# A change to a kernel

A Trainium2 kernel in Tile. Each change is traced through the code before it is run; then its result is given, and at the end why.

## The inputs

From the reference program:

~~~python
D_MODEL = 1024
BATCH = 1
SEQ = 1024
DEPTH = 1
DEC_BATCH = 8
DEC_SEQ = 4
PAST_LEN = 8192
PAGE_SIZE = 128
N_META = 16
D_MIX = 2 * D_MODEL
D_CONV_GRP = D_MODEL
D_SSM = D_MIX - D_CONV_GRP
SSM_HEAD_DIM = 64
SSM_HEADS = D_SSM // SSM_HEAD_DIM
SSM_GROUPS = 2
SSM_STATE = 128
SSM_CONV = 4
CHUNK = 128
CONF_KERNEL = 31
FFN_KERNEL = 3
D_FF = 2816
GN = SSM_GROUPS * SSM_STATE
XBC_DIM = D_SSM + 2 * GN
OFF_Z = 2 * D_CONV_GRP
OFF_XBC = OFF_Z + D_SSM
OFF_DT = OFF_XBC + XBC_DIM
IN_PROJ_DIM = OFF_DT + SSM_HEADS
EPS = 1e-5
kernel_name = "hymba_conformer_ssd_convffn_step"
_first_inputs = setup_inputs
_narrow_inputs = setup_inputs
~~~

The reference program's inputs, by name, type and shape:

~~~text
x_prompt: float32 [1, 1024, 1024]
x_sample: float32 [8, 4, 1024]
state_conf_conv: float32 [1, 8, 30, 1024]
state_xbc_conv: float32 [1, 8, 3, 1536]
state_ssm: float32 [1, 8, 16, 64, 128]
state_ffn_conv: float32 [1, 8, 2, 5632]
meta_tokens: float32 [16, 1024]
norm_mix_g: float32 [1, 1024]
w_in: float32 [1, 1024, 4624]
conf_conv_w: float32 [1, 31, 1024]
conf_conv_b: float32 [1, 1024]
conf_ln_g: float32 [1, 1024]
conf_ln_b: float32 [1, 1024]
ssm_conv_w: float32 [1, 4, 1536]
ssm_conv_b: float32 [1, 1536]
dt_bias: float32 [1, 16]
a_log: float32 [1, 16]
d_skip: float32 [1, 16]
ssm_norm_g: float32 [1, 1024]
w_out: float32 [1, 2048, 1024]
norm_ffn_g: float32 [1, 1024]
w_up: float32 [1, 1024, 5632]
ffn_conv_w: float32 [1, 3, 5632]
ffn_conv_b: float32 [1, 5632]
w_down: float32 [1, 2816, 1024]
norm_final_g: float32 [1024]
~~~

## The kernel

This version passes the check below. Parts that the changes do not touch are left out, as marked.

~~~python
from contextlib import ExitStack, contextmanager
import concourse.bass as bass
import concourse.tile as tile
from concourse import mybir
from concourse._compat import with_exitstack
F = mybir.dt.float32
R = mybir.dt.float32r
AF = mybir.ActivationFunctionType
ALU = mybir.AluOpType
AX = mybir.AxisListType
PSUM = bass.MemoryType.PSUM
P = 128
D = 1024
T = 1072
NP = 1040
NS = 32
NB = 8
KD = 8
FF = 2816
KF = 22
CH = [(0, 358), (358, 358), (716, 356)]
TT = [(128 * j, 128) for j in range(8)] + [(1024, 48)]
EPS = 1e-5
CW = 31
NH = 16
URGENT = 1
CND = 1
F0 = 12
CHO = [(F0, 354), (F0 + 354, 354), (F0 + 708, 352)]
HALF = [(F0, 266), (F0 + 532, 264)]
CG = [(0, 352), (352, 352), (704, 352)]
CHB = 3
XB = 6
HRB = 3
FZB = 1
CRB = 1
# ... lines 37 to 46 left out
XO = 2
CONV = 1_000_000
CVP = 1_000_000
LNP = None
XP = 500
PMM, PBK, PSM = 2, 4, 2
ORDER = ("p0 p1 z1 z0 x10 p2 x8 x0 x2 p3 p4 x6 z2 p5 x3 dt x7 x1 z3 s0 s0 s0 p6 s0 s0 s0 p7 x5 x4 x11 x9 s0 q0 s0 z4 z7 z6 l l z5 l l l h s1 s1 c0 r0 s1 q1 s1 s1 s0 c2 s1 c3 s1 s1 c4 s1 s0 c5 s1 c6 y0 y1 r1 c7")
@with_exitstack
def hybrid_kernel(ctx: ExitStack, tc: tile.TileContext, a: dict, outs: list):
    nc = tc.nc
# ... lines 57 to 59 left out
    def prio(p):
        old = tc.cur_priority
        tc.cur_priority = p
        yield
        tc.cur_priority = old
    const = ctx.enter_context(tc.tile_pool(name="const", bufs=1))
    wp = ctx.enter_context(tc.tile_pool(name="wp", bufs=2))
    qa = ctx.enter_context(tc.tile_pool(name="qa", bufs=4))
    qb = ctx.enter_context(tc.tile_pool(name="qb", bufs=2))
    dram = ctx.enter_context(tc.tile_pool(name="dram", bufs=1, space=bass.MemoryType.DRAM))
    ps_mm = ctx.enter_context(tc.tile_pool(name="ps_mm", bufs=PMM, space=PSUM))
    ps_bk = ctx.enter_context(tc.tile_pool(name="ps_bk", bufs=PBK, space=PSUM))
    ps_sm = ctx.enter_context(tc.tile_pool(name="ps_sm", bufs=PSM, space=PSUM))
    h_d = dram.tile([D, T], F, name="h_d")
    ob_d = dram.tile([D, T], F, name="ob_d")
    h2_d = dram.tile([D, T], F, name="h2_d")
    g0_d = dram.tile([FF, 528], F, name="g0_d")
    g1_d = dram.tile([FF, 528], F, name="g1_d")
    x_d = dram.tile([1536, T], F, name="x_d")
    y_d = dram.tile([D, T], F, name="y_d")
    z_d = dram.tile([D, T], F, name="z_d")
    acs_d = dram.tile([160, P], F, name="acs_d")
    e_d = dram.tile([160, P], F, name="e_d")
    def fmv(d):
        return d.rearrange("(k p) t -> p k t", p=P)
    def quad(nm, dt, pool=None):
        return (pool or qa).tile([P, 4, T], dt, tag="Q", name=nm)
    def chunk_tile(nm):
        return chp.tile([P, 358], F, tag="ch", name=nm)
    def bank(nm):
        return ps_bk.tile([P, 512], F, tag="bk", name=nm)
    def mm_bank(nm):
        return ps_mm.tile([P, 512], F, tag="mm", name=nm)
    def small(nm):
        return ps_sm.tile([P, 512], F, tag="sm", name=nm)
    def eo(t):
        return t.rearrange("p (m two) -> p two m", two=2)
    def h8(t):
        return t.rearrange("p (h c) -> p h c", c=64)
    def v4(t):
        return t.rearrange("p (k c) -> p k c", c=P)
    ident = const.tile([P, P], F, name="ident")
# ... lines 102 to 104 left out
    tri = const.tile([P, P], F, name="tri")
# ... lines 106 to 108 left out
    ones = const.tile([P, P], F, name="ones")
    nc.gpsimd.memset(ones, 1.0)
    ones_d = const.tile([P, 1], F, name="ones_d")
    nc.gpsimd.memset(ones_d, 1.0 / D)
    ones_g = const.tile([P, 1], F, name="ones_g")
    nc.gpsimd.memset(ones_g, 1.0 / 512)
    bones = const.tile([P, P], F, name="bones")
# ... lines 116 to 122 left out
    btri = const.tile([P, P], F, name="btri")
    nc.gpsimd.tensor_tensor(btri, bones, tri, op=ALU.mult)
    bsel = const.tile([3 * NS, NB], F, name="bsel")
    for r in range(3):
        nc.gpsimd.tensor_copy(bsel[NS * r:NS * r + NS], bones[:NS, 0:NS:4])
    mhalf = const.tile([P, 1], F, name="mhalf")
    nc.gpsimd.memset(mhalf, -0.5)
    def rsqrt(dst, src, n, w=1):
        nc.vector.tensor_scalar(dst, src, EPS, None, op0=ALU.add)
        nc.gpsimd.tensor_tensor(dst, dst, mhalf[:n].to_broadcast([n, w]), op=ALU.pow)
    i16 = const.tile([32, NH], F, name="i16")
    nc.gpsimd.tensor_tensor(i16, ident[:32, 0:16], ident[:32, 16:32], op=ALU.add)
    confv = const.tile([P, KD, 36], F, name="confv")
    xbcv = const.tile([P, 12, 29], F, name="xbcv")
    fsum = const.tile([P, KD, 17], F, name="fsum")
    dbc = const.tile([P, KD], F, name="dbc")
    dsrc = a["d_skip"][0].rearrange("(j two) -> two j", two=2)
    dtb = const.tile([P, NH], F, name="dtb")
    exp_a = const.tile([P, NH], F, name="exp_a")
    dts = const.tile([P, 10, NH], F, name="dts")
    dss = const.tile([P, 10, NH], F, name="dss")
    acs = const.tile([P, 10, NH], F, name="acs")
    cdt = const.tile([P, 10, NH], F, name="cdt")
    last = {}
    def chain(ins):
        ins = ins.ins
        if ins.engine in last:
            tc.add_manual_dep(ins, last[ins.engine].name,
                              mybir.DependencyInfo(mybir.DependencyClass.NoSync, mybir.DependencyReason.DATA),
                              reason="order of the start")
        last[ins.engine] = ins
    def load_raw(src, kk, place=None):
        raw = wp.tile([P, KD, P], F, tag="wr", name="wr") if place is None else \
            place.rearrange("p (k c) -> p k c", c=P)
        nc.sync.dma_start(raw[:, :kk, :], src.rearrange("(k p) c -> p k c", p=P))
        return raw
    def split_w(raw, kk):
        hi = wp.tile([P, KD, P], R, tag="wh", name="wh")
        lo = wp.tile([P, KD, P], R, tag="wl", name="wl")
        chain(nc.scalar.copy(hi[:, :kk, :], raw[:, :kk, :]))
        chain(nc.vector.tensor_tensor(lo[:, :kk, :], raw[:, :kk, :], hi[:, :kk, :].bitcast(F), op=ALU.subtract))
        return hi, lo
    def load_w(src, kk):
        raw = load_raw(src, kk)
        hi = wp.tile([P, KD, P], R, tag="wh", name="wh")
        lo = wp.tile([P, KD, P], R, tag="wl", name="wl")
        with prio(URGENT):
            nc.scalar.copy(hi[:, :kk, :], raw[:, :kk, :])
            nc.vector.tensor_tensor(lo[:, :kk, :], raw[:, :kk, :], hi[:, :kk, :].bitcast(F), op=ALU.subtract)
        return hi, lo
    def products(w, kk, mh, ml, ci, chained=False, order=None, tick=None, ch=CH):
        hi, lo = w
        c0, n = ch[ci]
        ps = mm_bank("mm")
        for j, k in enumerate(order or range(kk)):
            xh, xl = mh(k)[:, c0:c0 + n], ml(k)[:, c0:c0 + n]
            mm = [nc.tensor.matmul(ps[:, :n], hi[:, k, :], xh, start=(j == 0), stop=False),
                  nc.tensor.matmul(ps[:, :n], hi[:, k, :], xl, start=False, stop=False),
                  nc.tensor.matmul(ps[:, :n], lo[:, k, :], xh, start=False, stop=(j == kk - 1))]
            if chained and j == 0:
                chain(mm[0])
            if chained and j == kk - 1:
                chain(mm[2])
            if tick:
                tick(mm)
        return ps
    def gemm(w, kk, mh, ml, evac, chunks=(0, 1, 2), ch=CH, **kw):
        for ci in chunks:
            evac(ci, *ch[ci], products(w, kk, mh, ml, ci, ch=ch, **kw))
# ... lines 192 to 196 left out
    chp = sc.enter_context(tc.tile_pool(name="chp", bufs=CHB))
    pc = sc.enter_context(tc.tile_pool(name="pc", bufs=1))
    uh, ul = qk(u_hi), qk(u_lo)
    def gate(sgs):
        def ev(ci, c0, n, ps):
            sg = chunk_tile("sg")
            with prio(URGENT):
                nc.scalar.activation(sg[:, :n], ps[:, :n], AF.Tanh, scale=0.5)
            sgs.append(sg)
        return ev
    def glu(i, sgs, gs):
        gb = planes(i)
        def ev(ci, c0, n, ps):
            sg = sgs[ci]
            with prio(URGENT):
                n0 = min(n, NP - c0)
                nc.vector.scalar_tensor_tensor(gb[:, :, 15 + c0 // 2:15 + (c0 + n0) // 2], eo(sg[:, :n0]), 1.0,
                                               eo(ps[:, :n0]), op0=ALU.add, op1=ALU.mult)
                if n0 < n:
                    nc.vector.scalar_tensor_tensor(
                        gs[:, :, 30:34], sg[:, n0:n].rearrange("p (b t) -> p b t", t=4), 1.0,
                        ps[:, n0:n].rearrange("p (b t) -> p b t", t=4), op0=ALU.add, op1=ALU.mult)
        return ev
    def planes(i):
        return gq[i // 4][:, i % 4, :].rearrange("p (two m) -> p two m", two=2)
    with ExitStack() as s0:
        with tc.using_default_side("right"):
            p0 = s0.enter_context(tc.tile_pool(name="p0", bufs=1))
        xp, xs_, mt = a["x_prompt"][0], a["x_sample"].rearrange("b t d -> (b t) d"), a["meta_tokens"]
        xts = {}
        GR = [(0, 384), (384, 384), (768, 304)]
        def load_x(j):
            c0 = TT[j][0]
            xt = xts[j] = p0.tile([P, D], F, tag="xt", name="xt", bufs=XB)
            if j == 0:
                nc.sync.dma_start(xt[0:16, :], mt)
                nc.sync.dma_start(xt[16:P, :], xp[0:112, :])
            elif j < 8:
                nc.sync.dma_start(xt, xp[c0 - 16:c0 + 112, :])
            else:
                nc.sync.dma_start(xt[0:16, :], xp[1008:1024, :])
                nc.sync.dma_start(xt[16:48, :], xs_)
# ... lines 239 to 243 left out
        g8 = p0.tile([KD, P], F, name="g8")
        gt = p0.tile([P, KD], F, name="gt")
        dg = p0.tile([P, 3, P], F, name="dg")
        xT = [p0.tile([P, KD, 384], F, tag="xT", name="xT", bufs=2) for _ in range(3)]
        rt = [p0.tile([P, 3], F, name=f"rt{g}") for g in range(3)]
        prs = {}
        def square(j):
            n, g = TT[j][1], j // 3
            if j % 3 == 0:
                nc.gpsimd.memset(rt[g], 1.0)
            chain(nc.scalar.activation(junk[:n], xts[j][:n], AF.Square, scale=1.0 / 32,
                                       accum_out=rt[g][:n, j % 3:j % 3 + 1]))
        def turn(j):
            (c0, n), g = TT[j], j // 3
            o = c0 - GR[g][0]
            for q in range(2):
                px = bank("px")
                for k in range(4):
                    kk = 4 * q + k
                    chain(nc.tensor.transpose(px[:, k * P:k * P + n], xts[j][:n, kk * P:(kk + 1) * P], ident[:n, :n]))
                chain(nc.scalar.copy(xT[g][:, 4 * q:4 * q + 4, o:o + n], v4(px)[:, :, :n]))
        def rstd(g):
            chain(nc.vector.tensor_scalar(rt[g], rt[g], EPS, None, op0=ALU.add))
            nc.gpsimd.tensor_tensor(rt[g], rt[g], mhalf.to_broadcast([P, 3]), op=ALU.pow)
        def spread(g):
            chain(nc.vector.tensor_tensor(dg, ident.unsqueeze(1).to_broadcast([P, 3, P]),
                                          rt[g].unsqueeze(2).to_broadcast([P, 3, P]), op=ALU.mult))
            prs[g] = small("pr")
            chain(nc.tensor.matmul(prs[g][:, 0:3 * P], ones, dg.rearrange("p a b -> p (a b)"), start=True, stop=True))
        def two(g, i):
            c0, n = GR[g]
            hl = [u[i // 2][:, 2 * (i % 2):2 * (i % 2) + 2, c0:c0 + n] for u in (u_hi, u_lo)]
            return uf[:, 2 * i:2 * i + 2, :n], hl[0], hl[1]
        def scale(g, i):
            n = GR[g][1]
            for k in (2 * i, 2 * i + 1):
                chain(nc.vector.scalar_tensor_tensor(uf[:, k, :n], xT[g][:, k, :n], gt[:, k:k + 1], prs[g][:, :n],
                                                     op0=ALU.mult, op1=ALU.mult))
        def high(g, i):
            u, hi, lo = two(g, i)
            chain(nc.scalar.copy(hi, u))
        def low(g, i):
            u, hi, lo = two(g, i)
            chain(nc.vector.tensor_tensor(lo, u, hi.bitcast(F), op=ALU.subtract))
# ... lines 288 to 295 left out
        def load_vectors():
            nc.sync.dma_start(rv[0:31, :], a["conf_conv_w"][0])
            for i, nm in enumerate(("conf_conv_b", "conf_ln_g", "conf_ln_b", "ssm_norm_g", "norm_ffn_g")):
                nc.sync.dma_start(rv[31 + i:32 + i, :], a[nm])
            for h, rx in enumerate(rxs):
                cc = slice(768 * h, 768 * h + 768)
                nc.sync.dma_start(rx[0:24, :], a["state_xbc_conv"][0].rearrange("b r c -> (b r) c")[:, cc])
                nc.sync.dma_start(rx[24:28, :], a["ssm_conv_w"][0][:, cc])
                nc.sync.dma_start(rx[28:29, :], a["ssm_conv_b"][:, cc])
        def conv_vectors():
            pv = small("pv")
            for k in range(KD):
                chain(nc.tensor.transpose(pv[:, 36 * k:36 * k + 36], rv[:, k * P:(k + 1) * P], ident[:36, :36]))
            pvv = pv[:, 0:288].rearrange("p (k c) -> p k c", c=36)
            chain(nc.scalar.activation(confv[:, :, 0:CW], pvv[:, :, 0:CW], AF.Copy, scale=0.5))
            chain(nc.scalar.copy(confv[:, :, CW:36], pvv[:, :, CW:36]))
            chain(nc.vector.tensor_tensor(fsum[:, :, 0:15], confv[:, :, 0:30:2], confv[:, :, 1:31:2], op=ALU.add))
            chain(nc.vector.tensor_copy(fsum[:, :, 15:16], confv[:, :, 30:31]))
            chain(nc.vector.tensor_scalar(fsum[:, :, 16:17], confv[:, :, 31:32], 2.0, None, op0=ALU.mult))
        def xbc_vectors(h):
            rx = rxs[h]
            pv = small("pv")
            for k in range(6):
                chain(nc.tensor.transpose(pv[:, 29 * k:29 * k + 29], rx[:, k * P:(k + 1) * P], ident[:29, :29]))
            chain(nc.scalar.copy(xbcv[:, 6 * h:6 * h + 6, :].rearrange("p k c -> p (k c)"), pv[:, 0:174]))
        def other_vectors():
            for s in range(2):
                nc.sync.dma_start(dbc[64 * s:64 * s + 64, :], dsrc[s].partition_broadcast(64))
            nc.sync.dma_start(dtb, a["dt_bias"][0].partition_broadcast(P))
            nc.sync.dma_start(exp_a, a["a_log"][0].partition_broadcast(P))
            chain(nc.scalar.activation(exp_a, exp_a, AF.Exp))
        gs0 = pc.tile([P, NB, 34], F, tag="gs", name="gs", bufs=2)
# ... lines 328 to 374 left out
    with tc.using_default_side("right"):
        px_ = sx.enter_context(tc.tile_pool(name="pxb", bufs=2))
    def in_tile(col, evac):
        gemm(load_w(w_in[:, col:col + P], KD), KD, uh, ul, evac)
    class Rows:
        def __init__(self, pool, tag, cap, w, fixed=None):
            self.pool, self.tag, self.cap, self.w, self.todo, self.fixed = pool, tag, cap, w, [], fixed
        def slot(self, dsts):
            if not self.todo:
                self.ex = self.fixed[0] if self.fixed else self.pool.tile([P, self.cap * self.w], F, tag="ex" + self.tag, name="ex", bufs=1)
            self.todo.append(dsts)
            k = len(self.todo) * self.w
            return self.ex[:, k - self.w:k]
        def flush(self, force=False):
# ... lines 389 to 391 left out
            with prio(URGENT):
                pe = small("pe")
                nc.tensor.transpose(pe[:n, 0:P], self.ex[:, 0:n], ident)
                er = self.fixed[1] if self.fixed else self.pool.tile([P, P], F, tag="er", name="er", bufs=1)
# ... lines 396 to 403 left out
    def emit_pair(i):
# ... lines 405 to 408 left out
        gs = pc.tile([P, NB, 34], F, tag="gs", name="gs", bufs=2) if i else gs0
        st = pc.tile([120, 2, P], F, tag="st", name="st", bufs=2)
# ... lines 411 to 426 left out
        with prio(URGENT + 1):
            cs = pc.tile([P, NS], F, tag="cs", name="cs", bufs=2)
            pr = pc.tile([P, NB, 4, CW], F, tag="pr", name="pr", bufs=1)
# ... lines 430 to 433 left out
        HP = NP // 2
        with prio(CVP if CVP is not None else tc.cur_priority):
            E, O = gb[:, 0, :], gb[:, 1, :]
            z = pc.tile([P, 536], F, tag="fz", name="fz", bufs=FZB)
            nc.vector.tensor_tensor(z[:, 0:535], O[:, 0:535], E[:, 1:536], op=ALU.add)
            pe_ = pc.tile([P, HP + 1], F, tag="fp", name="fp", bufs=FZB)
            po_ = pc.tile([P, HP], F, tag="fo", name="fo", bufs=FZB)
            pz = pc.tile([P, HP], F, tag="fs", name="fs", bufs=FZB)
# ... lines 442 to 459 left out
    def emit_xbc(j):
        fb = px_.tile([P, 1099], F, tag="fb", name="fb")
# ... lines 462 to 464 left out
        def ev(ci, c0, n, ps):
            with prio(URGENT):
                n0 = min(n, NP - c0)
                nc.scalar.copy(fb[:, 3 + c0:3 + c0 + n0], ps[:, :n0])
                if n0 < n:
                    nc.scalar.copy(fs[:, :, 3:7], ps[:, n0:n].rearrange("p (b t) -> p b t", t=4))
# ... lines 471 to 477 left out
        dst = px_.tile([P, 1096], F, tag="xo", name="xo", bufs=XO)
# ... lines 479 to 491 left out
    def emit_z(j):
        zt = px_.tile([P, 1096], F, tag="xo", name="zo", bufs=XO)[:, 0:T]
        def ev(ci, c0, n, ps):
            with prio(URGENT):
                nc.scalar.copy(zt[:, c0:c0 + n], ps[:, :n])
        in_tile(2 * D + j * P, ev)
        nc.scalar.activation(zt, zt, AF.Silu)
        nc.sync.dma_start(z_d[j * P:(j + 1) * P, :], zt)
    def emit_dt():
        raw = sp[0].tile([P, KD, NH], F, name="wdr")
        nc.sync.dma_start(raw, w_in[:, 4608:4624].rearrange("(k p) c -> p k c", p=P))
        wd = sp[0].tile([P, KD, 2 * NH], R, name="wdh")
        nc.scalar.copy(wd[:, :, 0:NH], raw)
        nc.vector.tensor_tensor(wd[:, :, NH:], raw, wd[:, :, 0:NH].bitcast(F), op=ALU.subtract)
        dp = sp[0].tile([32, T], F, name="dp")
        for c0, n in CH:
            ps = ps_mm.tile([P, 512], F, tag="mm", name="mm")
# ... lines 509 to 515 left out
        for c, (c0, n) in enumerate(grp):
            nc.tensor.matmul(pdv[:n, c, :], dp[:, c0:c0 + n], i16, start=True, stop=True)
        q = lambda nm: sp[0].tile([P, 10, NH], F, name=nm)
# ... lines 519 to 557 left out
        for nm, dd, fn in (("ar", acs_d, AF.Copy), ("ae", e_d, AF.Exp)):
            dst = sp[0].tile([P, 2, P], F, name=nm)
# ... lines 560 to 564 left out
    sp = [None]
    left = {}
    def ssd(g, c, t0, L, mask, first=False, sample=False):
        p2 = sp[0]
# ... lines 569 to 571 left out
        xc = p2.tile([P, 6, P], F, tag="xc", name="xc", bufs=2)
# ... lines 573 to 578 left out
        xdt = p2.tile([P, 512], F, tag="xdt", name="xdt", bufs=2)
        if sample:
            kept = px_.tile([P, 1099], F, tag="fb", name="kept")
            xde, bt = kept[:NS, 0:512], kept[:NS, 512:640]
        else:
            xde = p2.tile([P, 512], F, tag="xde", name="xde", bufs=2)
            bt = p2.tile([P, P], F, tag="bt", name="bt", bufs=2)
# ... lines 586 to 597 left out
        cbm = p2.tile([P, P], F, tag="cbm", name="cbm", bufs=2)
        nc.vector.tensor_tensor(cbm[:L, :L], pb[:L, P:P + L], mask[:L, :L], op=ALU.mult)
        et = p2.tile([P, 4, P], F, tag="et", name="et", bufs=2)
# ... lines 601 to 613 left out
        for q2 in range(2):
            h0 = hg + 4 * q2
            ab = p2.tile([P, 4, P], F, tag="ab", name="ab", bufs=3)
# ... lines 617 to 647 left out
        if not sample:
            pst = bank("pst")
            nc.tensor.matmul(pst, bt[:L], xde[:L], start=True, stop=True)
            hn = p2.tile([P, 512], F, name=f"hT{g}") if first else hT[g]
            if first:
                nc.scalar.copy(hn, pst)
            else:
                if hna:
                    for h in range(8):
                        hs = slice(64 * h, 64 * h + 64)
                        nc.scalar.activation(hn[:, hs], hT[g][:, hs], AF.Copy, scale=cdt[:, c, hg + h:hg + h + 1])
                else:
                    nc.vector.tensor_tensor(h8(hn), h8(hT[g]), cdt[:, c, hg:hg + 8].unsqueeze(2).to_broadcast([P, 8, 64]),
# ... lines 661 to 663 left out
        zt = p2.tile([P, 4, P], F, tag="zt", name="zt", bufs=2)
# ... lines 665 to 669 left out
        zs = p2.tile([P, P], F, tag="cbm", name="zs", bufs=2)
# ... lines 671 to 673 left out
        rt = p2.tile([P, 1], F, tag="rt", name="rt")
        rsqrt(rt[:L], pn[:L, 0:1], L)
        rs = p2.tile([P, P], F, tag="rs", name="rs", bufs=2)
        nc.scalar.activation(rs[:L, :L], ident[:L, :L], AF.Copy, scale=rt[:L])
        nc.tensor.matmul(pn[:, P:P + L], ones[:L, :], rs[:L, :L], start=True, stop=True)
        nc.vector.tensor_tensor(y, y, pn[:, P:P + L].unsqueeze(1).to_broadcast([P, 4, L]), op=ALU.mult)
        nc.sync.dma_start(fmv(y_d)[:, 4 * g:4 * g + 4, cols], y)
    def sample_h0(g, b, place):
        pool, tag = place
        if tag == "ab":
            h0 = pool.tile([P, 4, P], F, tag=tag, name="h0", bufs=3)
        else:
            h0 = pool.tile([P, 2 * HALF[0][1]], F, tag=tag, name="h0")[:, 0:512].rearrange("p (q n) -> p q n", n=P)
        nc.sync.dma_start(h0, a["state_ssm"][0, b, 8 * g:8 * g + 8].rearrange("(q two) p n -> (two p) q n", two=2))
        return h0
    def sample_off(g, Cf):
        po = v4(bank("pos"))
        for b in range(NB):
            h0 = sample_h0(g, b, (sp[0], "ab"))
            hts = sp[0].tile([P, 4, P], F, tag="xdt", name="h0T", bufs=2)
            ph = bank("ph")
            for q in range(4):
                nc.tensor.transpose(ph[:, q * P:(q + 1) * P], h0[:, q, :], ident)
            nc.scalar.copy(hts.rearrange("p q n -> p (q n)"), ph)
            for q in range(4):
                nc.tensor.matmul(po[:, q, 4 * b:4 * b + 4], hts[:, q, :], Cf[:, 4 * b:4 * b + 4],
                                 start=True, stop=True)
        return po
    def sample_states(g):
        dec, xde, bt = left[g]
        def stack(t, f, rows):
            h1, h2, lo = [t[NS * r:NS * r + NS] for r in rows]
            nc.scalar.copy(h1, f)
            nc.scalar.copy(h2, f)
            nc.vector.tensor_tensor(lo, f, h1.bitcast(F), op=ALU.subtract)
        rr = px_.tile([P, 1099], R, tag="fb", name="rr")
        x3, t3, b3 = rr[:, 0:512], rr[:, 512:640], rr[:, 640:896].rearrange("p (b n) -> p b n", n=P)
        stack(x3, xde[:NS], (0, 2, 1))
        stack(t3, bt[:NS], (0, 1, 2))
        for b0 in range(0, NB, 2):
# ... lines 714 to 716 left out
            for q in range(4):
                nc.tensor.matmul(phs[q // 2][:, 256 * (q % 2):256 * (q % 2) + 256], x3[:3 * NS, q * P:(q + 1) * P],
                                 b3[:3 * NS], start=True, stop=True)
            for b in range(b0, b0 + 2):
                h0 = sample_h0(g, b, (pyt, "yt") if g else (sp[0], "ab"))
                for q in range(4):
                    o = 256 * (q % 2) + P * (b - b0)
                    nc.vector.scalar_tensor_tensor(h0[:, q, :], h0[:, q, :], dec[:, q, b:b + 1],
                                                   phs[q // 2][:, o:o + P], op0=ALU.mult, op1=ALU.add)
                nc.sync.dma_start(o_sssm[0, b, 8 * g:8 * g + 8].rearrange("(q two) p n -> (two p) q n", two=2), h0)
    def ssd_state_out(g):
        ph = bank("ph")
        for q in range(4):
            nc.tensor.transpose(ph[:, q * P:(q + 1) * P], hT[g][:, q * P:(q + 1) * P], ident)
        hs = sp[0].tile([P, 4, P], F, tag="zt", name="hs", bufs=2)
        nc.scalar.copy(hs.rearrange("p q n -> p (q n)"), ph)
        nc.sync.dma_start(o_pssm[0, 0, 8 * g:8 * g + 8].rearrange("(q two) p n -> (two p) q n", two=2), hs)
    def ssd_group(g):
        for c in range(8):
            yield lambda c=c: ssd(g, c, 128 * c, 128, tri, first=(c == 0))
        yield lambda: ssd(g, 8, 1024, 16, tri)
        yield lambda: ssd_state_out(g)
    def ln_part(p2, cf, b0, w):
        cns = []
        parts = [(o, min(P, w - o)) for o in range(0, w, P)]
        for o, n in parts:
            bs = p2.tile([P, 2, 6], F, tag="bs", name="bs", bufs=2)
# ... lines 744 to 750 left out
            mv = p2.tile([P, 4], F, tag="mv", name="mv", bufs=2)
# ... lines 752 to 755 left out
            cn = p2.tile([P, D], F, tag="cn", name="cn", bufs=2)
# ... lines 757 to 771 left out
    def split_c():
        c_hi.extend(quad(f"c_hi{i}", R) for i in range(2))
        c_lo.extend(quad(f"c_lo{i}", R) for i in range(2))
        for c0, n in CHO:
            for i in range(2):
                c, hi = gq[i][:, :, c0:c0 + n], c_hi[i][:, :, c0:c0 + n]
                nc.scalar.copy(hi, c)
                nc.vector.tensor_tensor(c_lo[i][:, :, c0:c0 + n], c, hi.bitcast(F), op=ALU.subtract)
    c_hi, c_lo, y_hi, y_lo = [], [], [], []
    def row_tile(nm):
        return px_.tile([P, 1096], F, tag="xo", name=nm, bufs=XO)[:, 0:T]
    def split_y(p, g, tiles):
        c0, n = HALF[p]
        for k in range(4 * g, 4 * g + 4):
            t = tiles()
            nc.sync.dma_start(t[:, :2 * n], y_d[k * P:(k + 1) * P, c0:c0 + 2 * n])
            sg = confv[:, k, 34:35]
            nc.scalar.activation(y_hi[p][:, k, :], t[:, :2 * n], AF.Copy, scale=sg)
            nc.vector.scalar_tensor_tensor(y_lo[p][:, k, :], t[:, :2 * n], sg, y_hi[p][:, k, :].bitcast(F),
                                           op0=ALU.mult, op1=ALU.subtract)
    def y_quads(p, pool):
        for lst, nm in ((y_hi, "y_hi"), (y_lo, "y_lo")):
            q = quad(nm, R, pool)
            lst.append(q.rearrange("p k t -> p (k t)")[:, :16 * HALF[p][1]].rearrange("p (k t) -> p k t", k=8))
    def out_c(m):
        hr = row_tile("hr")
        rows = slice(m * P, (m + 1) * P)
        nc.sync.dma_start(hr[:, F0:T], h_d[rows, F0:T])
        def ev(ci, c0, n, ps):
            with prio(URGENT):
                nc.vector.tensor_tensor(hr[:, c0:c0 + n], ps[:, :n], hr[:, c0:c0 + n], op=ALU.add)
            if ci == 2:
                nc.sync.dma_start(ob_d[rows, F0:T], hr[:, F0:T])
        return load_w(w_out[0:D, rows], KD), ev
    def ffn_rows_in(t0, tiles):
        nt = min(8, 44 - t0)
        rf = tiles()[:20, :]
        cc = slice(t0 * P, (t0 + nt) * P)
        nc.sync.dma_start(rf[0:16, :nt * P], a["state_ffn_conv"][0].rearrange("b r c -> (b r) c")[:, cc])
        nc.sync.dma_start(rf[16:19, :nt * P], a["ffn_conv_w"][0][:, cc])
        nc.sync.dma_start(rf[19:20, :nt * P], a["ffn_conv_b"][:, cc])
        def turn():
            pv = small("pv")
            for k in range(nt):
                nc.tensor.transpose(pv[:, 20 * k:20 * k + 20], rf[:, k * P:(k + 1) * P], ident[:20, :20])
            nc.scalar.copy(ffnv[:, t0:t0 + nt, :].rearrange("p k c -> p (k c)"), pv[:, 0:20 * nt])
        return turn
    lblocks = [(256 * j, 256) for j in range(4)] + [(1024, 48)]
    lns, yts = ExitStack(), ExitStack()
    items = ORDER.split()
    last_ssd = max(i for i, t in enumerate(items) if t[0] in "sq")
    first_y = None
    for it, item in enumerate(items):
        kind = item[0]
        if kind == "p":
            emit_pair(int(item[1:]))
        elif kind == "x":
            emit_xbc(int(item[1:]))
        elif kind == "z":
            emit_z(int(item[1:]))
        elif kind == "d":
            with tc.using_default_side("right"), tc.tile_pool(name="pdt", bufs=1) as sp[0], prio(URGENT + 3):
                emit_dt()
            with tc.using_default_side("right"):
                sp[0] = sd.enter_context(tc.tile_pool(name="ssd", bufs=1))
            work = {0: list(ssd_group(0)), 1: list(ssd_group(1))}
        elif kind == "s":
            work[int(item[1:])].pop(0)()
        elif kind == "q":
            ssd(int(item[1:]), 9, NP, NS, btri, sample=True)
        elif kind == "r":
            sample_states(int(item[1:]))
        elif kind == "l":
            if len(lblocks) == 5:
                sc.close()
                lnp = lns.enter_context(tc.tile_pool(name="pln", bufs=1))
            with prio(LNP if LNP is not None else tc.cur_priority):
                ln_part(lnp, gq, *lblocks.pop(0))
            if not lblocks:
                lns.close()
                pfv = ctx.enter_context(tc.tile_pool(name="pfv", bufs=1))
                ffnv = pfv.tile([P, 44, 20], F, name="ffnv")
        elif kind == "h":
            split_c()
        elif item == "c0":
            first2 = [out_c(m) for m in range(2)]
            for ci in range(3):
                for w, ev in first2:
                    gemm(w, KD, qk(c_hi), qk(c_lo), ev, (ci,), CHO)
        elif kind == "c":
            w, ev = out_c(int(item[1:]))
            gemm(w, KD, qk(c_hi), qk(c_lo), ev, ch=CHO)
        elif kind == "y":
            g = int(item[1:])
            if first_y is None:
                first_y = g
                y_quads(0, qb)
                pyt = yts.enter_context(tc.tile_pool(name="pyt", bufs=3))
            split_y(0, g, lambda: pyt.tile([P, 2 * HALF[0][1]], F, tag="yt", name="yt"))
        if it == last_ssd:
            assert not work[0] and not work[1]
            sd.close()
    sx.close()
    with tc.using_default_side("right"):
        qa2 = ctx.enter_context(tc.tile_pool(name="qa2", bufs=2, reuse_waits="tile"))
    yts.close()
    fs_ = ExitStack()
    pq = fs_.enter_context(tc.tile_pool(name="pq", bufs=1))
    shared = pq.tile([P, 2 * 532], F, name="shared")
    rsb, sq = shared[:, 0:532], shared[:, 532:1064]
    dgs = [bones, btri]
    rts = [pq.tile([P, 3], F, name=f"rt{i}") for i in range(2)]
    ys = ExitStack()
    pw = ys.enter_context(tc.tile_pool(name="pw", bufs=1, reuse_waits="tile"))
    hrs = [pw.tile([P, 532], F, name=f"hr{i}") for i in range(2)]
    sqt = pw.tile([P, 532], F, name="sqt")
    H = [pw.tile([P, KD, 532], F, name="H0"), None]
    tmp_tile = lambda nm: pw.tile([P, 4 * 266], F, tag="tmp", name=nm, bufs=2)
    korder = [(k + 4 * first_y) % 8 for k in range(8)]
    MB = ("B11", "B21", "T2", "T1", "B12", "T3", "B22", "T4")
    tq = [quad(f"tq{i}", R) for i in range(4)]
    H[1] = quad("H1", F, qb).rearrange("p k t -> p (k t)")[:, :8 * 528].rearrange("p (k t) -> p k t", k=8)
    tq.append(quad("tq4", R, qb))
    slots = [(q, i) for q in tq for i in range(4)]
    moving = [{}, {}]
    def put(p, nm, pair):
        n = HALF[p][1]
        for hl, (q, i) in enumerate(pair):
            off = 4 * 266 * i
            moving[p][nm, hl] = q.rearrange("p k t -> p (k t)")[:, off:off + 4 * n].rearrange("p (k t) -> p k t", k=4)
    for j, nm in enumerate(("B11", "B21", "B22", "T2", "T1", "T3", "T4")):
        put(0, nm, slots[2 * j:2 * j + 2])
    put(0, "B12", slots[16:18])
    pending = []
    def tick(mm):
        if tick.after:
            chain(mm[0])
            tick.after = False
        if pending:
            pending[0][0] -= 1
            if pending[0][0] <= 0:
                chain(mm[2])
                pending.pop(0)[1]()
                tick.after = True
    tick.after = False
    class Rstd:
        def __init__(self, p, ab):
            self.n = HALF[p][1]
            self.ab = ab
            self.rt = rts[ab]
            self.cut = [(o, min(P, self.n - o)) for o in range(0, self.n, P)]
        def sums(self):
            o0, rt = self.ab * self.n, self.rt
            with prio(URGENT):
                pn = small("pn")
                nc.vector.memset(rt, 1.0)
                for i, (o, w) in enumerate(self.cut):
                    chain(nc.tensor.matmul(pn[:w, i:i + 1], sq[:, o0 + o:o0 + o + w], ones_d, start=True, stop=True))
                for i, (o, w) in enumerate(self.cut):
                    nc.vector.tensor_scalar(rt[:w, i:i + 1], pn[:w, i:i + 1], EPS, None, op0=ALU.add)
                nc.gpsimd.tensor_tensor(rt, rt, mhalf.to_broadcast([P, 3]), op=ALU.pow)
        def spread(self):
            o0, rt = self.ab * self.n, self.rt
            with prio(URGENT):
                pr = small("pr")
                for i, (o, w) in enumerate(self.cut):
                    dg = dgs[i % 2]
                    nc.vector.tensor_scalar(dg[:w, :w], ident[:w, :w], rt[:w, i:i + 1], None, op0=ALU.mult)
                    chain(nc.tensor.matmul(pr[:, o:o + w], ones[:w, :], dg[:w, :w], start=True, stop=True))
                nc.scalar.copy(rsb[:, o0:o0 + self.n], pr[:, :self.n])
    def split(p, nm, src):
        hi, lo = moving[p][nm, 0], moving[p][nm, 1]
        nc.scalar.copy(hi, src)
        nc.vector.tensor_tensor(lo, src, hi.bitcast(F), op=ALU.subtract)
    def blocks(p):
        n, h = HALF[p][1], H[p]
        return h[:, 0:4, 0:n], h[:, 0:4, n:2 * n], h[:, 4:8, 0:n], h[:, 4:8, n:2 * n]
    def prepare(p):
        n, h = HALF[p][1], H[p]
        for k in range(KD):
            nc.vector.scalar_tensor_tensor(h[:, k, 0:2 * n], h[:, k, 0:2 * n], confv[:, k, 35:36], rsb[:, 0:2 * n],
                                           op0=ALU.mult, op1=ALU.mult)
            if k == 3:
                split(p, "B11", blocks(p)[0])
        for nm, b in (("B21", 2), ("B12", 1), ("B22", 3)):
            split(p, nm, blocks(p)[b])
    def combine(p):
        b11, b12, b21, b22 = blocks(p)
        sub = lambda o, x, y: nc.vector.tensor_tensor(o, x, y, op=ALU.subtract)
        sub(b11, b12, b11)
        sub(b12, b22, b12)
        sub(b22, b22, b11)
        split(p, "T2", b22)
        split(p, "T1", b11)
        sub(b21, b21, b22)
        split(p, "T3", b12)
        split(p, "T4", b21)
    turns = []
    def out_y(p):
        c0, n = HALF[p]
        ch = [(0, n), (n, n)]
        yk = lambda l: (lambda k: l[p][:, k, :])
        if p == 0:
            y_quads(1, qa2)
        for m in range(KD):
            hr = hrs[m % 2]
            nc.sync.dma_start(hr[:, :2 * n], ob_d[m * P:(m + 1) * P, c0:c0 + 2 * n])
            w = load_w(w_out[D:2 * D, m * P:(m + 1) * P], KD)
            t = sqt if m else sq
            last_m = m == KD - 1
            for ci in range(2):
                cs = slice(ci * n, ci * n + n)
                ps = products(w, KD, yk(y_hi), yk(y_lo), ci, order=korder, ch=ch, tick=tick)
                hv = H[p][:, m, cs]
                with prio(URGENT):
                    nc.vector.tensor_tensor(hv, ps[:, :n], hr[:, cs], op=ALU.add)
                    if last_m:
                        nc.scalar.activation(t[:, cs], hv, AF.Square)
                        nc.vector.tensor_tensor(sq[:, cs], sq[:, cs], t[:, cs], op=ALU.add)
                if last_m:
                    r = Rstd(p, ci)
                    pending.extend([[6, r.sums], [8, r.spread]] if ci == 0 else [[2, r.sums], [9, r.spread]])
            cs = slice(0, 2 * n)
            nc.sync.dma_start(h2_d[m * P:(m + 1) * P, c0:c0 + 2 * n], H[p][:, m, cs])
            if not last_m:
                with prio(URGENT):
                    nc.scalar.activation(t[:, cs], H[p][:, m, cs], AF.Square)
                    if m:
                        nc.vector.tensor_tensor(sq[:, cs], sq[:, cs], t[:, cs], op=ALU.add)
            if p == 0:
                if m in (0, 2):
                    split_y(1, m // 2, lambda: tmp_tile("yt"))
                elif m > 2:
                    turns.append(ffn_rows_in(8 * (m - 3), lambda: tmp_tile("rf")))
            if m > 3 and p == 0 or turns and p == 1:
                turns.pop(0)()
            if p == 1 and m == 0:
                turns.append(ffn_rows_in(40, lambda: tmp_tile("rf")))
            if p == 1 and m == 2:
                prepare(0)
                combine(0)
# ... lines 1013 to 1015 left out
    slots += [(q, i) for q in q2 for i in range(4)]
    for nm, j in (("B11", 14), ("T4", 16), ("T3", 18), ("B21", 20), ("B22", 22), ("T2", 24), ("T1", 26)):
        put(1, nm, slots[j:j + 2])
    put(1, "B12", slots[18:20])
    ys.close()
    pf = fs_.enter_context(tc.tile_pool(name="pf", bufs=1, reuse_waits="tile"))
    arena = pf.tile([P, 3232], F, name="arena")
    fbs = [[arena[:, 0:532], arena[:, 532:1064]], [arena[:, 1064:1610], arena[:, 1610:2156]]]
    cgs = [arena[:, 2156:2156 + 532], arena[:, 2688:2688 + 544]]
    cvs = [pf.tile([P, 530], F, name="cv0"), pf.tile([P, 544], F, name="cv1")]
    carry = acs[:, 0:2, 0:2]
    ffn_rows = Rows(None, "f", 7, 18, (tri, btri))
    sums = shared[:, 0:KD * P].rearrange("p (k c) -> p k c", c=P)
    halves = [0]
    def unit(src, kk=KD, pool=None):
        if pool is None:
            pool = (wp, wp, pf, pf)[halves[0] % 4]
            halves[0] += 1
        x = "2" if pool is pf else ""
        hi = pool.tile([P, KD, P], R, tag="wh" + x, name="wh", bufs=2)
        lo = pool.tile([P, KD, P], R, tag="wl" + x, name="wl", bufs=2)
        with prio(URGENT):
            nc.scalar.copy(hi[:, :kk, :], src)
            nc.vector.tensor_tensor(lo[:, :kk, :], src, hi[:, :kk, :].bitcast(F), op=ALU.subtract)
        return [(hi[:, k:k + 4, :], lo[:, k:k + 4, :]) for k in range(0, kk, 4)]
    def tile_weights(col, pool):
        return unit(load_raw(w_up[:, col:col + P], KD), pool=pool)
    def pair_weights(i):
        r1, r2 = [load_raw(w_up[:, c:c + P], KD, None if i % 2 == 0 else spare[:, KD * P * j:KD * P * (j + 1)])
                  for j, c in enumerate((i * P, (KF + i) * P))]
        a11, a12, a21, a22 = r1[:, 0:4, :], r1[:, 4:8, :], r2[:, 0:4, :], r2[:, 4:8, :]
        s1, s2 = sums[:, 0:4, :], sums[:, 4:8, :]
        u1 = unit(r1)
        with prio(URGENT):
            nc.vector.tensor_tensor(s1, a21, a22, op=ALU.add)
# ... lines 1051 to 1059 left out
    def block(w, p, ps, st, mv, start):
        hi, lo = w[st]
        bh, bl = moving[p][mv, 0], moving[p][mv, 1]
        n = HALF[p][1]
        kw = dict(skip_group_check=not start)
        for k in range(4):
            tick([nc.tensor.matmul(ps[:, :n], hi[:, k, :], bh[:, k, :], start=start and k == 0, stop=False, **kw),
                  nc.tensor.matmul(ps[:, :n], hi[:, k, :], bl[:, k, :], start=False, stop=False, **kw),
                  nc.tensor.matmul(ps[:, :n], lo[:, k, :], bh[:, k, :], start=False, stop=(k == 3), **kw)])
    def places(p, t):
        fb = fbs[p][t]
        if p == 0:
            return [[(fb[:, 0:266], slice(0, 266))], [(fb[:, 266:532], slice(0, 266))]]
        smp = fb[:, 498:546].rearrange("p (b t) -> p b t", t=6)[:, :, 2:6]
        return [[(fb[:, 2:266], slice(0, 264))], [(fb[:, 266:498], slice(0, 232)), (smp, slice(232, 264))]]
    def like(dst, src):
        return src.rearrange("p (b t) -> p b t", t=4) if len(dst.shape) == 3 else src
    def snapshot(ps, pl):
        with prio(URGENT):
            for dst, c in pl:
                nc.scalar.copy(dst, like(dst, ps[:, c]))
    def classic(i, p, ws):
        for t, (a1, a2) in enumerate(ws):
            for j in range(2):
                ps = (bank if t else mm_bank)("C")
                block({"w": a1}, p, ps, "w", f"B1{j + 1}", True)
                block({"w": a2}, p, ps, "w", f"B2{j + 1}", False)
                snapshot(ps, places(p, t)[j])
        finish_stage(i, p)
    def stage(i, p, w):
        X, Y, Z = {}, {}, {}
        g, v = places(p, 0), places(p, 1)
        def add(ps, pl):
            with prio(URGENT):
                for dst, c in pl:
                    nc.vector.tensor_tensor(dst, like(dst, ps[:, c]), dst, op=ALU.add)
        def first():
            X[0] = bank("X")
            block(w, p, X[0], "A11", "B11", True)
        def middle():
            snapshot(X[0], g[0])
            Y[0] = mm_bank("Y")
            block(w, p, Y[0], "A12", "B21", True)
            add(Y[0], g[0])
            block(w, p, X[0], "S2", "T2", False)
            snapshot(X[0], g[1])
            Z[0] = mm_bank("Z")
            block(w, p, Z[0], "S1", "T1", True)
            block(w, p, X[0], "S3", "T3", False)
            snapshot(X[0], v[1])
            add(Z[0], v[1])
        def end():
            block(w, p, X[0], "A22", "T4", False)
            snapshot(X[0], v[0])
            block(w, p, Z[0], "S4", "B22", False)
            add(Z[0], g[1])
            finish_stage(i, p)
# ... lines 1117 to 1167 left out
    KP = [(0, 8), (8, 8), (16, 6)]
    def g_tiles(c):
        n = CG[c][1]
        pools = [qa] * 4 if c % 2 == 0 else [qb, qb, qa2, qa2]
        qs = [quad(f"g{c}_{i}", R, pl).rearrange("p k t -> p (k t)") for i, pl in enumerate(pools)]
        return [lambda k, w=1, h=h: qs[2 * (k // 12) + h][:, (k % 12) * n:(k % 12 + w) * n] for h in range(2)]
    def load_g(c, g, k, raw):
        c0, n = CG[c]
        rv = raw.rearrange("p (k t) -> p k t", k=2)
        for d, o in ((g0_d, 0), (g1_d, 528)):
            lo, hi = max(c0, o), min(c0 + n, o + 528)
            if lo < hi:
                nc.sync.dma_start(rv[:, :, lo - c0:hi - c0],
                                  d.rearrange("(k p) t -> p k t", p=P)[:, k:k + 2, lo - o:hi - o])
        nc.scalar.copy(g[0](k, 2), raw)
        nc.vector.tensor_tensor(g[1](k, 2), raw, g[0](k, 2).bitcast(F), op=ALU.subtract)
    held = None
# ... lines 1185 to 1200 left out
    pb_ = ctx.enter_context(tc.tile_pool(name="pb", bufs=1, reuse_waits="tile"))
    gf = pb_.tile([P, D], F, name="gf")
    nc.sync.dma_start(gf, a["norm_final_g"].partition_broadcast(P))
    def down(c, g, after):
        c0, n = CG[c]
# ... lines 1206 to 1208 left out
        for m in range(KD):
            h = pb_.tile([P, 352], F, tag="hc", name="hc", bufs=12)
# ... lines 1211 to 1226 left out
            for k in ks[:2 if m < 3 else 1]:
                load_g(c + 1, nxt, k, pb_.tile([P, 2 * 352], F, tag="gr", name="gr", bufs=3))
# ... lines 1229 to 1231 left out
    def final_norm(c, hc, j, banks):
        o, n = [(0, 128), (128, 128), (256, 96)][j]
        yt = pb_.tile([P, D], F, tag="yt", name="yt", bufs=2)
        ss = pb_.tile([P, 4], F, tag="ss", name="ss", bufs=4)
# ... lines 1236 to 1250 left out
    class LastNorm:
        def __init__(self):
            self.blocks = [(0, 128), (128, 128), (256, 96)]
            q = quad("yl", F, qb).rearrange("p k t -> p (k t)")
            self.yt = [q[:, j * D:j * D + D] for j in range(3)]
            self.junk = q[:, 3 * D:3 * D + 512]
            self.ss = pb_.tile([P, 3, 3], F, name="ssl")
            self.rt = pb_.tile([P, 3], F, name="rtl")
            self.pts = [[None, None] for _ in self.blocks]
            self.parts = 0
            nc.vector.memset(self.ss, 1.0)
# ... lines 1262 to 1291 left out
    after = []
# ... lines 1293 to 1296 left out
        after = [lambda c=c, hc=hc, j=j, b=b: final_norm(c, hc, j, b) for j, b in enumerate((bank, small, bank))]
    last_norm.end(hc)
_INS = ["x_prompt", "x_sample", "state_conf_conv", "state_xbc_conv", "state_ssm", "state_ffn_conv", "meta_tokens",
# ... lines 1300 to 1302 left out
_OUTS = [(1, 1024, 1024), (8, 4, 1024), (1, 1, 30, 1024), (1, 1, 3, 1536), (1, 1, 16, 64, 128), (1, 1, 2, 5632),
         (1, 8, 30, 1024), (1, 8, 3, 1536), (1, 8, 16, 64, 128), (1, 8, 2, 5632)]
def kernel(**inputs):
# ... lines 1306 to 1312 left out
    for name in _INS:
        v = _np.ascontiguousarray(inputs[name])
        arrays[f"in_{name}_dram"] = v
        args[name] = nc.dram_tensor(f"in_{name}_dram", v.shape, _mybir.dt.from_np(v.dtype), kind="ExternalInput").ap()
    outs = [nc.dram_tensor(f"out_{i}_dram", shape, _mybir.dt.float32, kind="ExternalOutput").ap()
# ... lines 1318 to 1323 left out
~~~

## The check

Each version is built for the chip and then run in the instruction-level simulator with its race detector on. The run must end, and the outputs must be finite and agree with the reference within bounds. A version can fail by a data race, a semaphore race, a deadlock, NaN or inf, wrong values, a read of memory that it has not written, or a refusal by the build. The simulator fills memory that was never written with NaN and refuses most reads of bytes that still belong to an earlier tile. Tile gives a tile its slot at its first write; tiles of one tag take their slots in the order in which the code first writes them, while other ready work may be reordered; a deadlock over slots is found when the kernel is built.

## Change 1, to the kernel above

~~~diff
--- before.py
+++ after.py
@@ -50,7 +50,7 @@
 LNP = None
 XP = 500
 PMM, PBK, PSM = 2, 4, 2
-ORDER = ("p0 p1 z1 z0 x10 p2 x8 x0 x2 p3 p4 x6 z2 p5 x3 dt x7 x1 z3 s0 s0 s0 p6 s0 s0 s0 p7 x5 x4 x11 x9 s0 q0 s0 z4 z7 z6 l l z5 l l l h s1 s1 c0 r0 s1 q1 s1 s1 s0 c2 s1 c3 s1 s1 c4 s1 s0 c5 s1 c6 y0 y1 r1 c7")
+ORDER = ("p0 p1 z1 z0 x10 p2 x8 x0 x2 p3 p4 x6 z2 p5 x3 dt x7 x1 z3 s0 s0 s0 p6 s0 s0 s0 p7 x5 x4 x11 x9 s0 q0 s0 z4 z7 z6 l l z5 l l l h s1 s1 c0 s1 r0 s1 s1 q1 s0 c2 s1 c3 s1 s1 c4 s1 s0 c5 s1 c6 y0 y1 r1 c7")
 @with_exitstack
 def hybrid_kernel(ctx: ExitStack, tc: tile.TileContext, a: dict, outs: list):
     nc = tc.nc
@@ -680,16 +680,16 @@
         nc.sync.dma_start(fmv(y_d)[:, 4 * g:4 * g + 4, cols], y)
     def sample_h0(g, b, place):
         pool, tag = place
-        if tag == "ab":
-            h0 = pool.tile([P, 4, P], F, tag=tag, name="h0", bufs=3)
+        if tag != "tmp":
+            h0 = pool.tile([P, 4, P], F, tag=tag, name="h0", bufs=3 if tag == "ab" else None)
         else:
-            h0 = pool.tile([P, 2 * HALF[0][1]], F, tag=tag, name="h0")[:, 0:512].rearrange("p (q n) -> p q n", n=P)
+            h0 = pool.tile([P, 4 * 266], F, tag=tag, name="h0", bufs=3)[:, 0:512].rearrange("p (q n) -> p q n", n=P)
         nc.sync.dma_start(h0, a["state_ssm"][0, b, 8 * g:8 * g + 8].rearrange("(q two) p n -> (two p) q n", two=2))
         return h0
     def sample_off(g, Cf):
         po = v4(bank("pos"))
         for b in range(NB):
-            h0 = sample_h0(g, b, (sp[0], "ab"))
+            h0 = sample_h0(g, b, (ph0, "h0") if g else (sp[0], "ab"))
             hts = sp[0].tile([P, 4, P], F, tag="xdt", name="h0T", bufs=2)
             ph = bank("ph")
             for q in range(4):
@@ -718,7 +718,7 @@
                 nc.tensor.matmul(phs[q // 2][:, 256 * (q % 2):256 * (q % 2) + 256], x3[:3 * NS, q * P:(q + 1) * P],
                                  b3[:3 * NS], start=True, stop=True)
             for b in range(b0, b0 + 2):
-                h0 = sample_h0(g, b, (pyt, "yt") if g else (sp[0], "ab"))
+                h0 = sample_h0(g, b, (pw, "tmp") if g else (ph0, "h0"))
                 for q in range(4):
                     o = 256 * (q % 2) + P * (b - b0)
                     nc.vector.scalar_tensor_tensor(h0[:, q, :], h0[:, q, :], dec[:, q, b:b + 1],
@@ -793,6 +793,9 @@
         for lst, nm in ((y_hi, "y_hi"), (y_lo, "y_lo")):
             q = quad(nm, R, pool)
             lst.append(q.rearrange("p k t -> p (k t)")[:, :16 * HALF[p][1]].rearrange("p (k t) -> p k t", k=8))
+    def load_hr(p, m):
+        c0, n = HALF[p]
+        nc.sync.dma_start(H[p][:, m, 0:2 * n], ob_d[m * P:(m + 1) * P, c0:c0 + 2 * n])
     def out_c(m):
         hr = row_tile("hr")
         rows = slice(m * P, (m + 1) * P)
@@ -816,8 +819,19 @@
                 nc.tensor.transpose(pv[:, 20 * k:20 * k + 20], rf[:, k * P:(k + 1) * P], ident[:20, :20])
             nc.scalar.copy(ffnv[:, t0:t0 + nt, :].rearrange("p k c -> p (k c)"), pv[:, 0:20 * nt])
         return turn
+    fs_, ys = ExitStack(), ExitStack()
+    def open_out():
+        nonlocal shared, rts, pw, sqt
+        shared = pq.tile([P, 2 * 532], F, name="shared")
+        rts = [pq.tile([P, 3], F, name=f"rt{i}") for i in range(2)]
+        pw = ys.enter_context(tc.tile_pool(name="pw", bufs=1, reuse_waits="tile"))
+        sqt = pw.tile([P, 532], F, name="sqt")
+        H[0] = pw.tile([P, KD, 532], F, name="H0")
+    H = [None, None]
+    shared = rts = pw = sqt = None
+    tmp_tile = lambda nm: pw.tile([P, 4 * 266], F, tag="tmp", name=nm, bufs=3)
     lblocks = [(256 * j, 256) for j in range(4)] + [(1024, 48)]
-    lns, yts = ExitStack(), ExitStack()
+    lns, hs = ExitStack(), ExitStack()
     items = ORDER.split()
     last_ssd = max(i for i, t in enumerate(items) if t[0] in "sq")
     first_y = None
@@ -851,6 +865,8 @@
                 lns.close()
                 pfv = ctx.enter_context(tc.tile_pool(name="pfv", bufs=1))
                 ffnv = pfv.tile([P, 44, 20], F, name="ffnv")
+                pq = fs_.enter_context(tc.tile_pool(name="pq", bufs=1))
+                ph0 = hs.enter_context(tc.tile_pool(name="ph0", bufs=6))
         elif kind == "h":
             split_c()
         elif item == "c0":
@@ -859,6 +875,9 @@
                 for w, ev in first2:
                     gemm(w, KD, qk(c_hi), qk(c_lo), ev, (ci,), CHO)
         elif kind == "c":
+            if item == "c7":
+                for m in range(KD - 1):
+                    load_hr(0, m)
             w, ev = out_c(int(item[1:]))
             gemm(w, KD, qk(c_hi), qk(c_lo), ev, ch=CHO)
         elif kind == "y":
@@ -866,27 +885,18 @@
             if first_y is None:
                 first_y = g
                 y_quads(0, qb)
-                pyt = yts.enter_context(tc.tile_pool(name="pyt", bufs=3))
-            split_y(0, g, lambda: pyt.tile([P, 2 * HALF[0][1]], F, tag="yt", name="yt"))
+                hs.close()
+                open_out()
+            split_y(0, g, lambda: tmp_tile("yt"))
         if it == last_ssd:
             assert not work[0] and not work[1]
             sd.close()
+    load_hr(0, KD - 1)
     sx.close()
     with tc.using_default_side("right"):
         qa2 = ctx.enter_context(tc.tile_pool(name="qa2", bufs=2, reuse_waits="tile"))
-    yts.close()
-    fs_ = ExitStack()
-    pq = fs_.enter_context(tc.tile_pool(name="pq", bufs=1))
-    shared = pq.tile([P, 2 * 532], F, name="shared")
     rsb, sq = shared[:, 0:532], shared[:, 532:1064]
     dgs = [bones, btri]
-    rts = [pq.tile([P, 3], F, name=f"rt{i}") for i in range(2)]
-    ys = ExitStack()
-    pw = ys.enter_context(tc.tile_pool(name="pw", bufs=1, reuse_waits="tile"))
-    hrs = [pw.tile([P, 532], F, name=f"hr{i}") for i in range(2)]
-    sqt = pw.tile([P, 532], F, name="sqt")
-    H = [pw.tile([P, KD, 532], F, name="H0"), None]
-    tmp_tile = lambda nm: pw.tile([P, 4 * 266], F, tag="tmp", name=nm, bufs=2)
     korder = [(k + 4 * first_y) % 8 for k in range(8)]
     MB = ("B11", "B21", "T2", "T1", "B12", "T3", "B22", "T4")
     tq = [quad(f"tq{i}", R) for i in range(4)]
@@ -974,9 +984,10 @@
         if p == 0:
             y_quads(1, qa2)
         for m in range(KD):
-            hr = hrs[m % 2]
-            nc.sync.dma_start(hr[:, :2 * n], ob_d[m * P:(m + 1) * P, c0:c0 + 2 * n])
             w = load_w(w_out[D:2 * D, m * P:(m + 1) * P], KD)
+            if p:
+                for i in {0: (0, 1, 2), KD - 2: (), KD - 1: ()}.get(m, (m + 2,)):
+                    load_hr(p, i)
             t = sqt if m else sq
             last_m = m == KD - 1
             for ci in range(2):
@@ -984,7 +995,7 @@
                 ps = products(w, KD, yk(y_hi), yk(y_lo), ci, order=korder, ch=ch, tick=tick)
                 hv = H[p][:, m, cs]
                 with prio(URGENT):
-                    nc.vector.tensor_tensor(hv, ps[:, :n], hr[:, cs], op=ALU.add)
+                    nc.vector.tensor_tensor(hv, ps[:, :n], hv, op=ALU.add)
                     if last_m:
                         nc.scalar.activation(t[:, cs], hv, AF.Square)
                         nc.vector.tensor_tensor(sq[:, cs], sq[:, cs], t[:, cs], op=ALU.add)
@@ -992,20 +1003,20 @@
                     r = Rstd(p, ci)
                     pending.extend([[6, r.sums], [8, r.spread]] if ci == 0 else [[2, r.sums], [9, r.spread]])
             cs = slice(0, 2 * n)
-            nc.sync.dma_start(h2_d[m * P:(m + 1) * P, c0:c0 + 2 * n], H[p][:, m, cs])
             if not last_m:
                 with prio(URGENT):
                     nc.scalar.activation(t[:, cs], H[p][:, m, cs], AF.Square)
                     if m:
                         nc.vector.tensor_tensor(sq[:, cs], sq[:, cs], t[:, cs], op=ALU.add)
+            nc.scalar.dma_start(h2_d[m * P:(m + 1) * P, c0:c0 + 2 * n], H[p][:, m, cs])
             if p == 0:
                 if m in (0, 2):
                     split_y(1, m // 2, lambda: tmp_tile("yt"))
                 elif m > 2:
                     turns.append(ffn_rows_in(8 * (m - 3), lambda: tmp_tile("rf")))
-            if m > 3 and p == 0 or turns and p == 1:
+            if m > 3 and p == 0 or p == 1 and m in (0, 4):
                 turns.pop(0)()
-            if p == 1 and m == 0:
+            if p == 1 and m == 2:
                 turns.append(ffn_rows_in(40, lambda: tmp_tile("rf")))
             if p == 1 and m == 2:
                 prepare(0)
~~~

### Trace

1. Hunks in order.
 - `ORDER`: after `c0`, `r0 s1 q1 s1 s1` becomes `s1 r0 s1 s1 q1`.
 - `sample_h0`: the `"tmp"` tag gets a [P,1064] tile with `bufs=3`; other tags get [P,4,P].
 - `sample_off`: group 1 takes h0 from `ph0`. `sample_states`: group 0 from `ph0`, group 1 from `pw` tag `tmp`.
 - `load_hr`: new DMA of `ob_d` rows straight into `H[p]`.
 - `open_out`: `shared`, `rts`, `pw`, `sqt`, `H[0]` made at the first `y`; `pq` and `ph0` (6 slots) opened after the last `l`.
 - `c7` preceded by seven `load_hr(0, m)`; the eighth after the loop.
 - `split_y(0,...)` uses `tmp`; `hrs` and `pyt` are gone.
 - `out_y`: `load_hr(1,i)` ahead, add in place, `h2_d` store on the scalar queue, later popping of `turns`.

2. Item counts. Old text between `c0` and `c2` has s1 three times, s0 once, q1 and r0; the new has the same. The `assert not work[0] and not work[1]` therefore still holds at the last `s1` before `c6`.

3. Does moving r0 and q1 disturb tag `fb` (two slots in `px_`)? First writes run kept(q0), rr(r0), kept(q1), rr(r1), as before. rr(r0) needs the slot of an earlier x tile; kept(q1) needs the slot of kept(q0) or rr(r0), both last read by r0, which is written earlier; rr(r1) needs the other of these two slots. No cycle. How `dec` is stored is left out; q0 to r0 already spanned several `s` items.

4. Are the names bound when used? q0 calls `sample_off(0)`, whose conditional picks `sp[0]`, so `ph0` is not read. r0 and q1 follow `h`, and `ph0` is opened after the fifth `l`, before `h`. r1 follows y0, where `open_out()` binds `pw`. The `nonlocal` names have a binding in the enclosing function (`shared = rts = pw = sqt = None`), and `H = [None, None]` runs before the loop. `pq` is bound at the last `l`. This closes.

5. Is the pool order a stack? Left: ..., `pfv`, `pq`, `ph0`. At y0 `hs.close()` removes `ph0`, the top, then `pw` goes on `pq`. Right: `px_`, with `ssd` on top, closed at the last s1; `sx.close()` follows the loop, then `qa2`. `ys.close()` takes `pw` off before `pf` is placed on `pq`. LIFO throughout.

6. Space with `ssd` and `px_` both open. New left part above `qb`: `pfv` 3520, `pq` 4256+64=4320, `ph0` 6*2048=12288, together 20128 bytes. The passing kernel held, with the same two right pools (p6 and p7 after dt), `chp` 3*1440=4320 and `pc`: gs 2176, st 2048, cs 256, pr 3968, fz 2144, fp 2112, fo 2080, fs 2080, together 16864. That is 21184, so the new phase is at least 1056 bytes lower.

7. Space with `qa2`. Old `pw`: hr 2*2144, sqt 2144, H0 17024, tmp 2*4256, total 31968. New: sqt 2144, H0 17024, tmp 3*4256=12768, total 31936. It is 32 bytes smaller. At y0, `px_` prints 17.6 KB against the 34.3 KB of the later `qa2`, so that phase is lower unless its unseen tiles are large. Space closes.

8. Does `load_hr` read written DRAM? At `c7`, m=0..6: `out_c(0)` and `out_c(1)` ran in c0, 2..6 in c2..c6, each storing `ob_d[rows, F0:T]`, columns 12 to 1072. `HALF[0]` reads 12 to 544. Row 7 is loaded after c7. For p=1 the columns are 544 to 1072. `ob_d` is a Tile DRAM tile, so these read-after-write edges are drawn; the Trainium skill's DMA page says a queue alone would not order them, so the tracked semaphore is what matters.

9. Trips of the p=1 table: m=0 gives 0,1,2; m=1 gives 3; m=3 gives 5; m=5 gives 7; m=6 and 7 give nothing. All eight rows arrive before use. `H[1]` is a 528-wide view, 2n=528; `H[0]` is 532 wide, 2n=532. Every byte that the add reads is written.

10. Could the early first write of `H[1]` swap slots or stall? It takes a `qb` slot from y_hi/y_lo of half 0, freed after the m=7 products of p=0, whose weights are loaded earlier in code order. `tq4` is first written in `prepare(0)`, at p=1, m=2, still after `H[1]`. No wait points forward.

11. The add `tensor_tensor(hv, ps[:, :n], hv)` has one PSUM input and an SBUF output exactly equal to its other input. The Trainium skill's PSUM page permits one tensor input from PSUM for VectorE, so this is legal. Same-address elementwise use reads each element before writing it.

12. The store on the scalar queue follows the Square that reads the same row; both need the VectorE add. For m=7 both halves are done by then. Could `prepare(0)` overwrite `H[0]` while the store reads it? Tile records the store as a reader, so the later scaling waits. ScalarE may issue HWDGE transfers.

13. Tag `tmp`, three slots: eight `yt`, eight `h0` in r1, eight `yt` for half 1, then rf. In p=0, rf is appended at m=3..7 and popped at m=4..7, so one stays with at most two live. In p=1, m=0 pops it; m=2 appends rf(40); m=4 pops that. `turns` is never empty at a pop and ends empty before `ys.close()`. `ffnv` blocks 40..43 are then written before the printed FFN stages; lines 1013 to 1015 are left out but lie after the loop. rf uses at most 1024 of 1064 columns.

14. `H0`, `tmp` and `sqt` reuse bytes of `ph0` and `ssd`. Those tiles' users come before in code order, so waits on their release can be met. r1 updates h0 in `tmp`, stores it, and only then is the slot free. `bones` and `btri` are overwritten by `spread` after q1's use, as tracked accesses.

15. Weighing: no fault was found. The riskiest new access is the DMA into `H[0]` while the output projection is still running, closed by the `out_c` store order and the placement of `load_hr(0, KD - 1)` after `c7`. Residual doubt lies in unseen lines and tight space. The forecast is a pass.

Verdict before the run: it passes the check (chance of passing: 87 in 100).

### Result

The version passed the check. It also gave the right result on a Trainium2 chip.

## Why change 1 passed

A near version deadlocked:

~~~text
DeadlockException: Deadlock detected!
Tile rr_6675 (needed by I-6676, InstTensorCopy from kernel.py::706) is waiting for a slot of tag 'fb' of pool 'pxb' (bufs=2); all of that tag's slots are held by kept_4989, kept_6407.
Tile h0_6752 (needed by I-6753, InstDMACopy from kernel.py::687) is waiting for a slot of tag 'h0' (without tag= or offset=, a tile's tag is its name) of pool 'ph0' (bufs=6); all of that tag's slots are held by h0_6689, h0_6696, h0_6710, h0_6717, h0_6731, h0_6738.
[cut]
~~~

From that version to this one:

~~~diff
--- before.py
+++ after.py
@@ -51,5 +51,5 @@
 XP = 500
 PMM, PBK, PSM = 2, 4, 2
-ORDER = ("p0 p1 z1 z0 x10 p2 x8 x0 x2 p3 p4 x6 z2 p5 x3 dt x7 x1 z3 s0 s0 s0 p6 s0 s0 s0 p7 x5 x4 x11 x9 s0 q0 s0 z4 z7 z6 l l z5 l l l h s1 s1 c0 s1 q1 s1 r0 s1 s0 c2 s1 c3 s1 s1 c4 s1 s0 c5 s1 c6 y0 y1 r1 c7")
+ORDER = ("p0 p1 z1 z0 x10 p2 x8 x0 x2 p3 p4 x6 z2 p5 x3 dt x7 x1 z3 s0 s0 s0 p6 s0 s0 s0 p7 x5 x4 x11 x9 s0 q0 s0 z4 z7 z6 l l z5 l l l h s1 s1 c0 s1 r0 s1 s1 q1 s0 c2 s1 c3 s1 s1 c4 s1 s0 c5 s1 c6 y0 y1 r1 c7")
 @with_exitstack
 def hybrid_kernel(ctx: ExitStack, tc: tile.TileContext, a: dict, outs: list):
~~~

Tag `fb` of `px_` has two slots, and the reordered `ORDER` could most easily have broken there. `kept` from q0 lives until r0 has read it, through `stack` and as `dec` in its last h0 update. In the same r0, the first write of `rr` needs a second `fb` slot.

The passing order puts `r0` before `q1`. After the last x item, `x9`, the first writes run kept(q0), rr(r0), kept(q1), rr(r1). rr(r0) takes the slot that an x tile gave up, kept(q1) takes the slot of kept(q0) or rr(r0), whichever r0 gives up first, and rr(r1) takes the other.

The near version differs only in `ORDER`, where `q1` comes before `r0`. The message shows both slots held by `kept_4989` and `kept_6407`, the tiles of q0 and q1, since only a sample `ssd` call makes a `kept`, while `rr_6675` waits. q0's tile cannot be freed before r0 reads it into `rr`, and q1's waits for r1, later still. The wait on `ph0` is likely a consequence: r0's products need `rr`, so the six `h0` tiles in use are never updated and stored, and the seventh, `h0_6752`, finds no slot.

The deciding rule comes from the stated check and the message: a slot is given at first write, in code order within a tag, and is kept until its tile's last use.

The trace in hindsight. Step 3 decided it: it listed the four `fb` first writes in order and named r0 as the last reader of kept(q0). Step 15 ranked the DMA into `H[0]` as riskiest, while the near version broke on the order that step 3 had closed.

The recounted sums agree: 20128 against 21184 bytes, 31968 against 31936, and the column ranges 12 to 544 and 544 to 1072.

Steps 6 and 7 rested partly on left-out pool tiles, step 13 on left-out lines, and step 14 on a guess at which freed bytes `pw` reuses. The build settles that space and slots suffice. The chip run gave the right result, so the loads into `H[p]` and the in-place add hold there as well.

To carry over. When work items that share a small slot tag are reordered, list that tag's first writes in the new order and, for each, name the last use of the tile whose slot it takes. If that use comes at or after the waiting write in a chain that needs it, as with `r0` behind `q1` on two slots, the build deadlocks.
